# A change to a kernel

A Trainium2 kernel in raw Bass. Each change is traced through the code before it is run; then its result is given, and at the end why.

## The inputs

From the reference program:

~~~python
D_MODEL = 1024
BATCH = 1
SEQ = 512
DEPTH = 2
GRID_W = 64
CTX_LEN = 256
D_MIX = D_MODEL
D_RWKV = D_MIX // 4
RWKV_HEAD_DIM = 64
RWKV_HEADS = D_RWKV // RWKV_HEAD_DIM
DECAY_LORA = 64
ICL_LORA = 64
D_CONV = D_MIX // 4
CONV_WIDTH = 3
D_ATTN = D_MIX // 2
DIFF_HEAD_DIM = 64
DIFF_V_DIM = 2 * DIFF_HEAD_DIM
DIFF_HEADS = D_ATTN // DIFF_V_DIM
Q_BLOCK = 128
ROPE_THETA = 10000.0
ROPE_AXIS_DIM = DIFF_HEAD_DIM // 2
NORM_EPS = 1e-6
RWKV_GN_EPS = 64e-5
IN_SPLITS = (D_RWKV, D_RWKV, D_RWKV, DECAY_LORA, DECAY_LORA, ICL_LORA, ICL_LORA, D_RWKV,
             D_CONV, D_CONV, D_CONV, D_CONV,
             D_ATTN, D_ATTN, D_ATTN, D_ATTN)
D_IN = 4 * D_RWKV + 2 * DECAY_LORA + 2 * ICL_LORA + 4 * D_CONV + 4 * D_ATTN
CHUNK = 64
N_LEFT_CHUNKS = 8
BAND = (N_LEFT_CHUNKS + 1) * CHUNK
HEAD_DIM = 64
N_HEADS_A = 8
N_HEADS_B = 8
A_W = N_HEADS_A * HEAD_DIM
B_W = N_HEADS_B * HEAD_DIM
MIX_W = A_W + B_W
REL_CLIP = 256
LRU_WIDTH = D_MODEL
LRU_BLOCKS = 4
CONV_WIDTH_2 = 4
def setup_inputs(seed=0):
    out = dict(first_inputs(seed))
    for name, value in second_inputs(seed + 1).items():
        if name != "x":
            out[name + "_2"] = value
    return out
def setup_inputs(seed=0):
    import zlib
    import numpy as np
    out = dict(_drawn_inputs(seed))
    spreads = {}
    factors = {'rwkv_w_up': 5.761,
     'rwkv_ln_g': 3.906,
     'rwkv_ln_b': 30.235,
     'diff_subln_g': 2.734,
     'rg_b_a_2': 58.555,
     'rg_b_i_2': 27.394}
    for name, (base, spread) in spreads.items():
        noise = np.random.default_rng([zlib.crc32(name.encode()), seed]).standard_normal(out[name].shape)
        drawn = base * np.exp(spread * noise) if base else spread * noise
        out[name] = __import__('jax').numpy.asarray(drawn.astype(out[name].dtype))
    for name, factor in factors.items():
        out[name] = (out[name] * factor).astype(out[name].dtype)
    return out
~~~

## The kernel

This version passes the check below. Parts that the changes do not touch are left out, as marked.

~~~python
import itertools
import math
from contextlib import ExitStack
import numpy as np
import concourse.bass as bass
from concourse import mybir
ALU = mybir.AluOpType
ACT = mybir.ActivationFunctionType
AXX = mybir.AxisListType.X
F32 = mybir.dt.float32
F32R = mybir.dt.float32r
P = 128
D = 1024
NB = D // P
SEQ, CTX = 512, 256
TOK = SEQ + CTX
NT = TOK // P
DEPTH = 2
CH = 64
# ... lines 20 to 39 left out
def constant_columns():
    cols, parts = {}, []
    def put(name, a):
        cols[name] = (sum(p.shape[1] for p in parts), a.shape[1])
        parts.append(a.astype(np.float32))
# ... lines 45 to 52 left out
    for d in range(2):
        before = t[:, None] < s[None, :] if d == 0 else t[:, None] > s[None, :]
# ... lines 55 to 62 left out
    put("reset", np.tile(np.arange(TOK // CH * (CH + 1)) % (CH + 1) != 0, (P, 1)))
# ... lines 64 to 74 left out
def build_program(nc, t, out):
    with ExitStack() as ctx:
# ... lines 77 to 94 left out
        VC = place("VC", [P, 3, P])
# ... lines 96 to 100 left out
        mix = place("mix", [P, NB, TOK])
# ... lines 102 to 117 left out
        ident, headones, ones, ident2, pick = cc("ident"), cc("headones"), cc("ones"), cc("ident2"), cc("pick")
        PW = [ctx.enter_context(nc.psum_tensor(f"PW{i}", [P, 1024], F32)) for i in range(4)]
        def bank(i):
            return PW[i // 2][:, (i % 2) * 512:(i % 2) * 512 + 512]
# ... lines 122 to 127 left out
        class Signal:
            def __init__(self, name, total):
                self.sem, self.base = S(name), totals.get(name, 0)
                totals[name] = self.base + total
# ... lines 132 to 135 left out
        def add_stage(name, body, iters, ntok, rhs, outs):
            st = dict(name=name, body=body, iters=iters, ntok=ntok, rhs=rhs, outs=outs, U=len(body), no=len(outs))
# ... lines 138 to 151 left out
        def turns(st):
            n, lo = st["iters"], 1 if st["g0"] == 0 or "ready" in st or "ramp" in st or "first" in st else 0
# ... lines 154 to 168 left out
        def sp_stage(sp, st):
            def do(i, last):
                for u, (v, k0, kb, c0, cstep, o, first, fin) in enumerate(st["body"]):
                    g = i * st["U"] + (st["g0"] + u)
                    wait_pos(sp, S("w_split"), g - 1)
                    sp.dma_start(wraw[:, u % 2, 0:kb, :], v[:, k0:k0 + kb, bass.ds(i * cstep + c0, P)]) \
                        .then_inc(S(f"w_landed{u % 2}"), 16)
            run_turns(sp, st, do)
# ... lines 177 to 190 left out
        def split_and_evac(eng, which, part, st):
            def do(i, last):
                for u, desc in enumerate(st["body"]):
# ... lines 194 to 196 left out
                    if nxt is not None and not ("ramp" in st and isinstance(i, int) and i == 0 and u == 0):
                        part(eng, i, st, u + 1, nxt)
# ... lines 199 to 210 left out
        def pe_ramp(pe, st, ramp, accs, rhs, n):
            pe.wait_ge(S("w_split"), st["g0"] + 2)
            for k in range(8):
                if k == 7:
                    ramp.pe_sum(pe, 7)
                pe.wait_ge(*ramp.ready(k))
# ... lines 217 to 226 left out
        def pe_stage(pe, st):
            def do(i, last):
                if "ramp" in st and isinstance(i, int) and i == 0:
                    for _ in pe_ramp(pe, st, st["ramp"], [PW[o][:, 0:st["ntok"]] for o in range(2)], st["rhs"], st["ntok"]):
                        pass
                    return
                for u, (v, k0, kb, c0, cstep, o, first, fin) in enumerate(st["body"]):
# ... lines 234 to 241 left out
                    for s0, s1 in SEGS[st["ntok"]]:
                        acc = PW[o % 2][:, s0:s1]
                        for k in range(kb):
                            if "ready" in st and isinstance(i, int) and i == 0 and u == 0 and s0 == 0:
                                pe.wait_ge(*st["ready"](k))
# ... lines 247 to 252 left out
        class Dense:
            def __init__(self, name, units, rhs, ready=None):
                self.units, self.rhs, self.ready = units, rhs, ready
                self.ramp = sum(len(u["segs"]) for u in units[:2]) if ready else 0
# ... lines 257 to 282 left out
            def pe_ramp(self, e):
                rhi, rlo = self.rhs
                e.wait_ge(S("w_split"), self.st["g0"] + 2)
                for k in range(8):
                    e.wait_ge(*self.ready(k))
# ... lines 288 to 297 left out
                for _ in range(self.chunks(0) + self.chunks(1) - 8):
# ... lines 299 to 302 left out
            def sp(self, sp):
                sp_stage(sp, self.st)
            def pe(self, e):
                rhi, rlo = self.rhs
                g0 = self.st["g0"]
                if self.ready:
# ... lines 309 to 336 left out
            def act(self, a):
                for i, (u, j, s0, s1, last) in enumerate(self.segs):
                    for c in range(len(self.ks(i))):
                        if c == 0 and i:
                            self.evac(a, i - 1)
                        if c == 1 and j == 0 and not (self.ready and u == 0):
# ... lines 343 to 348 left out
            def dve(self, v):
                for i, (u, j, s0, s1, last) in enumerate(self.segs):
                    for c in range(len(self.ks(i))):
                        if c == 2 and j == 0 and not (self.ready and u == 0):
                            nxt = self.body[u + 1] if u + 1 < len(self.body) else self.st["next"]
# ... lines 354 to 359 stand in the diff
        def to(dest, func=ACT.Copy, ntok=None):
            def ev(eng, i, o, acc):
                n = acc.shape[1]
                d = dest[:, bass.ds(i * 2 + o, 1), 0:n].rearrange("p a n -> p (a n)")
# ... lines 364 to 383 left out
        assert all(CONST_AT[n_][0] < NEARLY for n_ in ("ident", "ones", "pick"))
# ... lines 385 to 396 left out
        def sp_rows(sp):
            def rows(i, at, ap, n):
                sp.dma_start(VR[at:at + n, i, :], ap).then_inc(S("vec_rows"), 16)
# ... lines 400 to 421 left out
            for n, key in (("mix_pre", "norm_mix_pre_2"), ("mix_post", "norm_mix_post_2"),
                           ("ffn_pre", "norm_ffn_pre_2"), ("ffn_post", "norm_ffn_post_2")):
                rows(2, b[n], t[key].rearrange("l (k p) -> (l k) p", p=P), 16)
            for l in range(DEPTH):
                sp.dma_start(lamb[:, l, :], t["diff_lambda"][l].rearrange("a b -> (a b)").unsqueeze(0)
                              .to_broadcast([P, 256])).then_inc(S("lam_rows"), 16)
        N_ROWS = 16 * (12 * DEPTH + 9)
        def sp_inputs(sp):
            for dst, src in ((const[:, 0:NEARLY], t["const"][:, 0:NEARLY]),
                             (crow[0:8, :], t["c"][0].rearrange("(k p) -> k p", p=P)),
                             (crow[8:16, :], t["c_ctx"].rearrange("(k p) -> k p", p=P))):
                sp.dma_start(dst, src).then_inc(S("first_inputs"), 16)
            for T in range(NT):
                src = t["x"][0, T * P:(T + 1) * P, :] if T < 4 else t["ctx"][0, (T - 4) * P:(T - 3) * P, :]
                sp.dma_start(xtok[:, T, :], src).then_inc(S(f"x_landed{T}"), 16)
            sp_rows(sp)
# ... lines 438 to 463 left out
        def pe_inputs(pe):
            pe.wait_ge(S("first_inputs"), 48)
            pe.transpose(bank(6)[:, 496:512], crow[0:16, :], ident[0:16, 0:16]).then_inc(S("c_cols"), 1)
            for r in range(2 * NT):
# ... lines 468 to 475 left out
                if r == 2 * NT - 3:
                    pe.wait_ge(S("vec_rows"), N_ROWS)
                    for i, n in ((0, LROWS), (1, LROWS), (2, B2ROWS)):
                        ins = pe.transpose(bank(6)[:, i * P:i * P + n], VR[0:n, i, :], ident[0:n, 0:n])
# ... lines 480 to 518 left out
        def dve_inputs(dve):
# ... lines 520 to 532 left out
            for T in range(NT):
# ... lines 534 to 536 left out
                if T < 2:
                    dve.tensor_copy(diag[:, T, 0, :], ident)
                dve.tensor_scalar(diag[:, T % 2, 1, :], ident, xroot[:, T:T + 1], None, ALU.mult) \
# ... lines 540 to 571 left out
        def dve_lambdas(dve):
# ... lines 573 to 582 left out
            E, A, Q, R, Z = (ltmp[:, i, :] for i in range(5))
# ... lines 584 to 654 left out
        def stream_phase(*sts, before=(), pe=None, dve=None, act=None):
            for what in ("ready", "first"):
                if before and what in before[-1]:
                    sts[0][what] = before[-1][what]
            def engine(which, stage, after):
                def run(e):
                    for part in before:
                        if which in part:
                            part[which](e)
                    for st in sts:
                        stage(e, st)
# ... lines 666 to 672 stand in the diff
            a.activation(work, sums, ACT.Ln, scale=1.0 / count, bias=eps)
            a.drain()
            return a.activation(dst, work, ACT.Exp, scale=-0.5)
        def squares_beside(name, m, place_at, make_stage):
            ring = place_at(f"msq_{name}", [P, 2, TOK], 0)
            total = place_at(f"msum_{name}", [P, TOK], 6 * K1)
# ... lines 679 to 687 left out
            def add(eng, i, o):
                w = st["ntok"]
                eng.wait_ge(S(f"evac_done{o % 2}"), i + (st["o0"] // 2 + 1))
                eng.tensor_tensor(total[:, 0:w], total[:, 0:w], ring[:, o, 0:w], ALU.add)
                eng.drain().then_inc(added.sem, 1)
            st["after"] = add
            def zero(v):
                v.memset(total[:], 0.0)
# ... lines 696 to 698 left out
            return st, total, dict(dve=zero, act=table)
# ... lines 700 to 703 left out
        def post_norm(name, m, total, ntok, gcol):
            segs = SEGS[ntok]
            _, root, rstd, tmp = norm_buffers("post" + name)
            summed, rooted, xnew = (Signal(f"post_{n_}", c) for n_, c in (("summed", 1), ("rooted", 1), ("x", NB)))
            def act(a):
                a.wait_ge(summed.sem, summed.at(1))
                inverse_root(a, rstd[:, 0:ntok], root[:, 0:ntok], PW[2][:, 0:ntok], D, epsc[:, 0:1]) \
                    .then_inc(rooted.sem, 1)
            def pe(e):
# ... lines 713 to 718 stand in the diff
                    for s, (s0, s1) in enumerate(segs):
                        v.scalar_tensor_tensor(out=tmp[:, b % 2, s0:s1], in0=m[:, b, s0:s1], scalar=gcol(b, s),
                                               in1=rstd[:, s0:s1], op0=ALU.mult, op1=ALU.mult)
                    if b:
# ... lines 723 to 728 left out
            return dict(pe=pe, act=act, dve=dve, xnew=xnew)
        def pre_norm(name, ntok, gcol, shift, xnew=None, into=None):
# ... lines 731 to 752 left out
                    ins.then_inc(rounded.sem, 1)
            def pe(e):
                for b in range(NB):
                    e.wait_ge(made.sem, made.at(b + 1))
# ... lines 757 to 762 stand in the diff
                    for s, (s0, s1) in enumerate(segs):
                        ins = v.scalar_tensor_tensor(out=to_lo[:, b, s0:s1], in0=tmp[:, b % 2, s0:s1], scalar=shift(b, s),
                                                     in1=to_hi[:, b, s0:s1].bitcast(F32), op0=ALU.add, op1=ALU.subtract)
# ... lines 766 to 777 left out
            return dict(pe=pe, act=act, dve=dve, ready=lambda k: (low_done.sem, low_done.at(k + 1)))
        class Ramp:
            def __init__(self, name, m, total, gpost, gpre, into):
                self.m, self.total, self.gpost, self.gpre, self.into = m, total, gpost, gpre, into
# ... lines 782 to 788 left out
                     ("pre_summed", NB), ("pre_rounded", NB), ("pre_low", NB), ("pre_rooted", 1)))
            def ready(self, k):
                return self.low.sem, self.low.at(k + 1)
            def halves(self, ap):
# ... lines 793 to 798 stand in the diff
                 .then_inc(self.summed.sem, 1)
            def act(self, a, st):
                a.wait_ge(self.summed1.sem, self.summed1.at(1))
                inverse_root(a, self.root1, self.work, self.halves(PW[2][:, 0:SEQ]), D, epsc[:, 0:1]).then_inc(self.rooted1.sem, 1)
# ... lines 803 to 833 left out
        def split_mix(ntok):
            hr, low_done = Signal("mix_rounded", NB), Signal("mix_low", NB)
            def act(a):
                for b in range(NB):
                    a.activation(hhi[:, b, 0:ntok], mix[:, b, 0:ntok], ACT.Copy).then_inc(hr.sem, 1)
            def dve(v):
                for b in range(NB):
                    v.wait_ge(hr.sem, hr.at(b + 1))
                    v.tensor_tensor(hlo[:, b, 0:ntok], mix[:, b, 0:ntok], hhi[:, b, 0:ntok].bitcast(F32),
                                    ALU.subtract).then_inc(low_done.sem, 1)
            return dict(act=act, dve=dve, ready=lambda k: (low_done.sem, low_done.at(k + 1)))
        def conv_mixer(l, full, before, late=None):
# ... lines 846 to 850 left out
            def put(j, func):
                return lambda a, s0, s1, acc: a.activation(cb[:, j, s0:s1], acc, func)
            units = [dict(w=kview(t["w_in"][l]), k0=0, kb=8, col=C_CONV + P * j, segs=SEGS[n],
                          evac=put(j, ACT.Silu if j >= 6 else ACT.Copy)) for hp in range(2) for j in (2 + hp, 4 + hp, hp, 6 + hp)]
            dense = Dense(f"conv{l}", units, (hhi, hlo), ready=before[-1]["ready"])
# ... lines 856 to 873 left out
            def dve_gated(v, hp):
                evacuated(v, 4 * hp + 2)
                v.tensor_tensor(y[:, 0:n], y[:, 0:n], cb[:, hp, 0:n], ALU.mult)
                v.drain()
                evacuated(v, 4 * hp + 3)
                v.tensor_tensor(mix[:, 2 + hp, 0:n], y[:, 0:n], cb[:, 6 + hp, 0:n], ALU.mult)
                v.drain()
            order = []
            for i in range(8):
                for c in range(dense.chunks(i)):
                    order.append(("unit", i))
                    if i in (2, 6) and c == 3:
                        order.append(("conv", i // 4))
                    if i == 4 and c == 3:
                        order.append(("gated", 0))
# ... lines 889 to 894 left out
            order.append(("unit", 8))
            if late:
                order.append(("turned", MFIRST + 7))
            order.append(("gated", 1))
            def pe_program(e):
                for part in before:
                    part["pe"](e)
                units_ = dense.pe(e)
                for name, i in order:
                    if name == "unit":
# ... lines 905 to 909 left out
            def act_program(a):
                for part in before:
                    part["act"](a)
                    if part is before[0] and not late:
                        hi_part(a, 0, dense.st, 1, dense.body[1])
                units_ = dense.act(a)
                for name, i in order:
                    if name == "unit":
# ... lines 918 to 920 left out
            def dve_program(v):
                if not late:
                    lo_part(v, 0, dense.st, 1, dense.body[1])
                for part in before:
                    part["dve"](v)
                units_ = dense.dve(v)
                for name, i in order:
                    if name == "unit":
# ... lines 929 to 931 left out
                    elif name == "gated":
                        dve_gated(v, i)
# ... lines 934 to 938 left out
            def sp_program(sp):
                for part in before:
                    if "sp" in part:
                        part["sp"](sp)
                dense.sp(sp)
            phase(f"conv{l}", sp=sp_program, pe=pe_program, act=act_program, dve=dve_program,
                  **({"pool": pool_inputs} if late else {}))
        def attention(l, full):
# ... lines 947 to 963 left out
            def put(dest, h):
                return lambda a, s0, s1, acc: a.activation(dest[:, h, s0:s1], acc, ACT.Copy)
            def ringed(dest, h, sig, count):
                def ev(a, s0, s1, acc):
                    if h >= 2 and s0 == 0:
                        a.wait_ge(sig.sem, sig.at(count))
# ... lines 970 to 979 left out
            for h in range(4):
                for j, (dest, c0, m) in enumerate(((q, C_AQ, n), (k, C_AK, TOK), (vch, C_AV, TOK))):
                    ev = ringed(dest, h, *((sc_, 2 * HS * (h - 1)), (sc_, 2 * HS * (h - 1)), (vt, 2 * (h - 1)))[j])
                    units.append(dict(w=w, k0=0, kb=8, col=c0 + P * h, segs=SEGS[m], evac=ev))
            for h in range(4):
                units.append(dict(w=w, k0=0, kb=8, col=C_AZ + P * h, segs=SEGS[n], evac=put(z, h)))
# ... lines 986 to 1009 left out
            def part(i, half):
                nk = keys(i)[1]
                return (range(0, min(4, nk)), range(4, nk))[half]
            def pe_turn(e, i, half):
                kts = part(i, half)
# ... lines 1015 to 1047 left out
            def pe_sums(e, h, is_ctx):
# ... lines 1049 to 1051 left out
                e.matmul(bank(7)[:, 0:w], ones, osb[:, 1, 0:w], start=True, stop=True).then_inc(osum.sem, 1)
# ... lines 1053 to 1139 left out
            for h in range(4):
                nxt = range(3 * (h + 1), 3 * (h + 2)) if h < 3 else range(12, 16)
                total = sum(dense.chunks(u) for u in nxt)
# ... lines 1143 to 1170 left out
            def pe_program(e):
# ... lines 1172 to 1186 left out
            def act_program(a):
# ... lines 1188 to 1206 left out
            def dve_program(v):
# ... lines 1208 to 1222 left out
            silu, gated = Signal("attn_silu", 4), Signal("attn_gated", 1)
# ... lines 1224 to 1227 left out
            def dve_gate(v):
# ... lines 1229 to 1231 left out
                v.drain().then_inc(gated.sem, 1)
            return dict(act=act_gate, dve=dve_gate, done=(gated.sem, gated.at(1)))
        def rwkv(l, full, gates):
# ... lines 1235 to 1273 left out
            def put(dest, o, func=ACT.Copy):
                def ev(a, s0, s1, acc):
                    if dest is lora and o == 0 and s0 == 0:
                        a.wait_ge(*gates["done"])
                    return a.activation(dest[:, o, s0:s1], acc, func)
                return ev
# ... lines 1280 to 1403 left out
            def engine(e, units_, jobs, first=None):
                if first:
                    first(e)
                for u in range(len(stream_units)):
                    for c in range(dense.chunks(u)):
                        next(units_, None)
                        for what, *args in jobs.get((u, c), ()):
                            what(e, *args)
                next(units_, None)
# ... lines 1413 to 1430 left out
            def count(name, n):
                return Signal(f"rw_{name}", n * NBATCH)
            decays, r_decays, ends, AR_made, BK_made = (count(n_, 2) for n_ in ("decays", "r_decays", "ends", "AR", "BK"))
            Lb, Lk, turned_ab, turned_kw = (count(n_, 1) for n_ in ("Lb", "Lk", "turned_ab", "turned_kw"))
            mb, mk, unit, xt, ab_out, kw_out = (count(n_, m_) for n_, m_ in (
# ... lines 1436 to 1469 left out
            def pe_p1(e, j, lv, d):
                if lv == 0:
                    wait(e, unit, 1, j, 1)
# ... lines 1473 to 1504 left out
            def pe_scores(e, j, i):
# ... lines 1506 to 1516 left out
                ins.then_inc((Lb, Lk)[i].sem, 1)
            def pe_turned(e, j, i):
# ... lines 1519 to 1531 left out
                for d in range(2):
                    for hp in range(2):
                        ins = e.transpose(bank(d)[:, 256 + hp * P:256 + (hp + 1) * P], BK[:, d, hp, 2 + i, :], ident)
# ... lines 1535 to 1559 left out
            def pe_own(e, j, step):
# ... lines 1561 to 1566 left out
                for hp, what, four in steps_of(step):
                    if what and not has_y(j):
                        continue
                    for part in range(2):
                        for d, pi, e_ in four:
                            re, rp, dh = half(e_), half(pi), 4 * d + 2 * hp + e_
                            vv = vtok[rp, T[d], (2 * hp + e_) * CH:(2 * hp + e_ + 1) * CH]
                            if what == 0:
                                l_, r_ = ((MBj[rp, dh, 2, :], AWj[rp, dh, 0, :]), (MKj[rp, dh, 0, :], vv))[part]
                            else:
                                l_, r_ = ((AWj[rp, dh, 0, :], MBj[rp, dh, 1, :]), (vv, MKj[rp, dh, 1, :]))[part]
                            ins = e.matmul(own_at(d, hp, pi, re, what), l_, r_, start=step + hp + what + part == 0,
                                           stop=step + hp + part == 3 and what == int(has_y(j)))
# ... lines 1580 to 1646 left out
            def keys_and_queries(g, j, d):
                s = tiles(j)[d]
                A, R = AR[:, d, :, 0, :], AR[:, d, :, R_of(j), :]
# ... lines 1650 to 1671 left out
            def dve_mask(v, j, i, e_):
                M = (MB, MK)[i][j % 2]
                wait(v, (Lb, Lk)[i], 1, j, 1)
# ... lines 1675 to 1677 left out
            def dve_unit(v, j):
                v.drain()
                L = MB[j % 2][:, :, 0, :]
                v.tensor_tensor(L, L, ident2.unsqueeze(1).to_broadcast([P, 8, CH]), ALU.add).then_inc(unit.sem, 1)
# ... lines 1682 to 1726 left out
            def dve_y(v, j, added):
                if added is y_own:
                    wait(v, own_out, 1, j, 1)
                if has_y(j):
                    for d in range(2):
                        s = tiles(j)[d]
                        y = mix[:, 0:2, s].rearrange("p h (i b) -> p h i b", i=2)
# ... lines 1734 to 1736 left out
            def slot(s):
                b, a = s - 1, s + 1
                for name, j, lv, d in (
# ... lines 1740 to 1742 left out
                        ("p23", s, 2, 0), ("y_own", b, 0, 0), ("ends", a, 0, 0), ("p23", s, 2, 1), ("p1", s, 3, 0), ("Lb", a, 0, 0),
                        ("mask_b", a, 0, 0), ("p1", s, 3, 1), ("mask_b", a, 1, 0), ("decayed", b, 0, 0), ("p23", s, 3, 0),
                        ("p23", s, 3, 1), ("p1", s, 4, 0), ("Lk", a, 0, 0), ("mask_k", a, 0, 0), ("p1", s, 4, 1),
                        ("chain", b, 0, 0), ("mask_k", a, 1, 0), ("state", b, 0, 0), ("p23", s, 4, 0), ("p23", s, 4, 1),
                        ("decayed", b, 1, 0), ("ab", a, 0, 0), ("p1", s, 5, 0), ("p1", s, 5, 1), ("unit", a, 0, 0),
                        ("ab_out", a, 0, 0), ("chain", b, 1, 0), ("state", b, 1, 0), ("y", b, 0, 0), ("p23", s, 5, 0),
                        ("p23", s, 5, 1), ("decays", a + 1, 0, 0), ("kw", a, 0, 0), ("r_decays", a + 1, 0, 0), ("kw_out", a, 0, 0)):
                    if 0 <= j < NBATCH:
# ... lines 1751 to 1756 stand in the diff
                    elif name == "p23":
                        pe_p23(e, j, lv, d)
                    elif name == "xa":
                        pe_xa(e, j)
# ... lines 1761 to 1763 left out
                        pe_own(e, j, lv)
                    elif name == "chain":
                        pe_chain(e, j, lv)
                    elif name in ("Lb", "Lk"):
# ... lines 1768 to 1773 stand in the diff
                for name, j, lv, d in program:
                    if name == "p23":
                        act_X(a, j, lv, d)
                    elif name == "xa_out":
# ... lines 1778 to 1791 left out
            def dve_scan(v):
# ... lines 1793 to 1795 left out
                for name, j, lv, d in program:
# ... lines 1797 to 1804 left out
                    elif name == "unit":
# ... lines 1806 to 1823 left out
            phase("rwkv chunks", pe=pe_scan, act=act_scan, dve=dve_scan, pool=pool_scan)
            y = mix[:, 0:2, :]
# ... lines 1826 to 1854 left out
            def act_high(a, b):
                if b < 2:
                    a.wait_ge(y_done.sem, y_done.at(b + 1))
                a.activation(hhi[:, b, 0:n], mix[:, b, 0:n], ACT.Copy).then_inc(rounded.sem, 1)
            def dve_low(v, b):
                v.wait_ge(rounded.sem, rounded.at(at_[b]))
                v.tensor_tensor(hlo[:, b, 0:n], mix[:, b, 0:n], hhi[:, b, 0:n].bitcast(F32), ALU.subtract).then_inc(low_done.sem, 1)
# ... lines 1862 to 1897 left out
            return dict(pe=pe_read, act=act_read, dve=dve_read, first=pe_first_unit)
        phase_of = {}
        before = []
        in_arena = lambda name, shape, off: arena(name, shape, off=48 * K1 + off)
        for l in range(DEPTH):
# ... lines 1903 to 1905 left out
            if l == 0:
                conv_mixer(l, full, [dict(sp=sp_inputs, pe=pe_inputs, act=act_inputs, dve=dve_inputs, ready=first_ready)],
                           late=True)
            else:
                conv_mixer(l, full, before + [pre_norm(f"{l}", TOK, v(0), v(1), before[0]["xnew"])])
# ... lines 1911 to 1913 left out
            st, total, zero = squares_beside(f"{l}", m, in_arena,
                                             lambda ev: plain(f"wout{l}", t["w_out"][l], 0, 8, n, (hhi, hlo), ev))
            stream_phase(st, before=[zero, read_out])
            if full:
                before = [post_norm(f"{l}", m, total, n, v(2))]
        b2 = lambda name, base=0: (lambda b: VC[:, 2, B2ROW[name] + base + b:B2ROW[name] + base + b + 1])
        def attn2(m, total, gpost):
# ... lines 1921 to 1924 left out
            mhi = place("mix2hi", [P, NB, SEQ], F32R, at=at_mix)
            mlo = place("mix2lo", [P, NB, SEQ], F32R, at=at_mix + 16 * K1)
# ... lines 1927 to 1953 left out
            g0, o0, nu = st["g0"], st["o0"], st["U"]
            ramp = Ramp("mix0", m, total, gpost, b2("mix_pre"), h2)
            def evacuated(o):
                return S(f"evac_done{o % 2}"), o0 // 2 + o // 2 + 1
            def pe_units(e):
                for half, _ in enumerate(pe_ramp(e, st, ramp, (bank(0), bank(1)), h2, SEQ)):
# ... lines 1960 to 1975 left out
            def act_units(a):
                for u in range(nu):
                    for kk in range(8):
                        if kk == 1 and u:
                            hi_part(a, 0, st, u + 1, body[u + 1] if u + 1 < nu else st["next"])
                        yield
            def dve_units(v):
# ... lines 1983 to 1985 left out
                for u in range(nu):
                    for kk in range(8):
                        if kk == 0 and u:
                            evac(u - 1)
                        if kk == 2 and u:
                            lo_part(v, 0, st, u + 1, body[u + 1] if u + 1 < nu else st["next"])
                        yield
                evac(nu - 1)
# ... lines 1994 to 2082 left out
            def act_out(a, tr):
                a.wait_ge(sg["pv"], tr + 1)
                a.activation(mhi[:, block_of(tr), :], bank(7), ACT.Copy).then_inc(sg["mixhi"], 1)
# ... lines 2086 to 2154 left out
            def dve_out(v, tr):
                v.wait_ge(sg["mixhi"], tr + 1)
                b = block_of(tr)
                v.tensor_tensor(mlo[:, b, :], bank(7), mhi[:, b, :].bitcast(F32), ALU.subtract).then_inc(sg["out"], 1)
# ... lines 2159 to 2169 left out
            order = [("unit", 0)] * (24 - HALF) + [("slot", -1, 1)] + [("unit", 0)] * HALF
            for s in range(STEPS + 3):
                for half in range(2):
                    order.append(("slot", s, half))
                    if s < STEPS - 4:
                        order += [("unit", 0)] * HALF
                    elif s == STEPS - 4 and half == 0:
                        order.append(("unit", 0))
            def merged(units, slot):
                def run(e):
                    todo = units(e)
                    for item in order:
                        if item[0] == "unit":
# ... lines 2183 to 2186 left out
            def pe_program(e):
                ramp.pe(e)
                merged(pe_units, pe_slot)(e)
            def act_program(a):
                ramp.act(a, st)
                merged(act_units, act_slot)(a)
            def dve_program(v):
                ramp.dve(v, st)
                merged(dve_units, dve_slot)(v)
            def sp_units(sp):
                for u, (v, k0, kb, c0, cstep, o, first, fin) in enumerate(body):
                    if u == 2:
                        sp.wait_ge(S("phase_end"), 3 * phase_of["attn2"])
                        sp.wait_ge(S("bias_stored"), 16)
                        src = bass.AP(fwdd.tensor, fwdd.offset, [[1, P], [LR, 8], [1, SEQ]])
                        sp.dma_start(bias[:, :, :], src).then_inc(S("bias_tile"), 16)
                    sp.wait_ge(S("w_split"), g0 + u - 1)
                    sp.dma_start(wraw[:, u % 2, 0:kb, :], v[:, k0:k0 + kb, c0:c0 + P]).then_inc(S(f"w_landed{u % 2}"), 16)
            def pool_program(pool):
# ... lines 2206 to 2208 left out
            phase("attention 2", sp=sp_units, pool=pool_program, pe=pe_program, act=act_program, dve=dve_program)
            return mhi, mlo
        def ffn(l, m, total, gpost):
# ... lines 2212 to 2216 left out
            ramp = Ramp(f"ffn{l}", m, total, gpost, b2("ffn_pre", 8 * l), (hhi, hlo))
# ... lines 2218 to 2226 left out
            def dve_gated(eng, i, o):
                if o == 0:
                    return
                eng.drain()
                eng.wait_ge(silu.sem, i + silu.at(1))
                eng.tensor_tensor(gb[:, 1, :], gb[:, 0, :], gb[:, 1, :], ALU.mult)
                eng.drain()
                hi = fhi[:, bass.ds(i, 1), :].rearrange("p a n -> p (a n)")
                eng.tensor_copy(hi, gb[:, 1, :])
                eng.drain()
                lo = flo[:, bass.ds(i, 1), :].rearrange("p a n -> p (a n)")
                eng.tensor_tensor(lo, gb[:, 1, :], hi.bitcast(F32), ALU.subtract)
                eng.drain()
            body = [(wg, 0, 8, 0, P, 0, True, True), (wu, 0, 8, 0, P, 1, True, True)]
            st_gu = add_stage(f"gateup{l}", body, FB, SEQ, (hhi, hlo), [("dve", ev_gate), ("dve", ev_up)])
            st_gu["ramp"], st_gu["after"], st_gu["after_act"] = ramp, dve_gated, act_silu
            def pe_program(e):
                ramp.pe(e)
                pe_stage(e, st_gu)
            def act_program(a):
                ramp.act(a, st_gu)
                split_and_evac(a, "act", hi_part, st_gu)
            def dve_program(v):
                ramp.dve(v, st_gu)
                split_and_evac(v, "dve", lo_part, st_gu)
            phase(f"gateup{l}", sp=lambda sp: sp_stage(sp, st_gu), pe=pe_program, act=act_program,
                  dve=dve_program)
# ... lines 2254 to 2259 left out
            st, total, zero = squares_beside(f"f{l}", m, in_arena2, lambda ev: add_stage(
                f"down{l}", body, NB // 2, SEQ, (fhi, flo), [("act", ev)] * 2))
            stream_phase(st, before=[zero])
            return m, total
        def recurrent(m, total, gpost):
# ... lines 2265 to 2269 left out
            xr, A, U, xc, gate, TH = (here_at(n_, j) for j, n_ in enumerate(("rgx", "rgA", "rgU", "rgxc", "rggate", "rgTH")))
            mlo, mhi = here_at("mix3lo", 0, F32R), here_at("mix3hi", 1, F32R)
            xcr, gm, p1, lns, lnd, mul, hs, gel, gp, mh, ml = (S(f"rg_{n_}") for n_ in (
                "xc", "mm", "gates", "logs", "logdiff", "mult", "hs", "gelu", "gated", "mixhi", "mixlo"))
            col = lambda name, i: VC[:, 2, B2ROW[name] + i:B2ROW[name] + i + 1]
            body, outs = [], []
            for u in range(16):
                body.append((w, 0, 8, 1024 + P * u if u < 8 else P * (u - 8), 0, u, True, True))
                def ev(eng, i, o, acc, u=u):
                    return ramp.scale(eng, xr[:, u, :] if u < 8 else gate[:, u - 8, :], acc)
                outs.append(("dve", ev))
            st = add_stage("rgxg", body, 1, SEQ, h2, outs)
            g0, o0, nu = st["g0"], st["o0"], st["U"]
            ramp = Ramp("mix1", m, total, gpost, b2("mix_pre", 8), h2)
            def evacuated(o):
                return S(f"evac_done{o % 2}"), o0 // 2 + o // 2 + 1
            def pe_units(e):
                for half, _ in enumerate(pe_ramp(e, st, ramp, (bank(0), bank(1)), h2, SEQ)):
# ... lines 2288 to 2303 left out
            def act_units(a):
                for u in range(nu):
                    for kk in range(8):
                        if kk == 1 and u:
                            hi_part(a, 0, st, u + 1, body[u + 1] if u + 1 < nu else st["next"])
                        yield
            def dve_units(v):
# ... lines 2311 to 2313 left out
                for u in range(nu):
                    for kk in range(8):
                        if kk == 0 and u:
                            evac(u - 1)
                        if kk == 2 and u:
                            lo_part(v, 0, st, u + 1, body[u + 1] if u + 1 < nu else st["next"])
                        yield
                evac(nu - 1)
# ... lines 2322 to 2346 left out
            def act_gates(a, b):
# ... lines 2348 to 2351 left out
                a.activation(TH[:, b, :], A[:, b, :], ACT.Tanh, scale=scl[:, 6, b:b + 1]).then_inc(p1, 1)
# ... lines 2353 to 2355 left out
            def act_logs(a, b):
# ... lines 2357 to 2359 left out
                a.activation(xr[:, b, :], TH[:, b, :], ACT.Ln, scale=2.0, bias=epsc[:, 3:4])
                a.activation(A[:, b, :], A[:, b, :], ACT.Exp, scale=scl[:, 6, 8 + b:9 + b])
                a.drain()
                a.activation(TH[:, b, :], TH[:, b, :], ACT.Ln, bias=1.0).then_inc(lns, 1)
            def dve_logs(v, b):
                v.wait_ge(lns, b + 1)
                v.tensor_tensor(TH[:, b, :], xr[:, b, :], TH[:, b, :], ALU.subtract).then_inc(lnd, 1)
            def act_mult(a, b):
                a.wait_ge(lnd, b + 1)
                a.activation(TH[:, b, :], TH[:, b, :], ACT.Exp, scale=0.5).then_inc(mul, 1)
            def dve_scan(v, b):
                v.wait_ge(mul, b + 1)
                v.tensor_tensor(U[:, b, :], U[:, b, :], TH[:, b, :], ALU.mult)
                v.drain()
                v.tensor_tensor_scan(TH[:, b, :], A[:, b, :], U[:, b, :], 0.0, ALU.mult, ALU.add).then_inc(hs, 1)
# ... lines 2375 to 2384 stand in the diff
            def dve_mixlo(v, b):
                v.wait_ge(mh, b + 1)
                v.tensor_tensor(mlo[:, b, :], TH[:, b, :], mhi[:, b, :].bitcast(F32), ALU.subtract).then_inc(ml, 1)
            beside = {}
            def put(at, *names):
                beside.setdefault(at, []).extend(names)
            for pair in range(4):
                put(16 * pair + 19, ("conv", pair))
            for b, at in enumerate((29, 33, 45, 49, 76, 81, 86, 91)):
                put(at, ("gates", b))
                put(at + 2, ("input", b))
            for first, at in ((0, 53), (4, 94)):
                for j in range(4):
                    put(at + 4 * j, ("logs", first + j))
# ... lines 2399 to 2413 stand in the diff
                for name, b in order:
                    if name == "unit":
                        next(dense, None)
                    elif name == "gates":
                        pe_gates(e, b)
            def act_program(a):
                ramp.act(a, st)
                dense = act_units(a)
                for name, b in order:
                    if name == "unit":
# ... lines 2424 to 2430 left out
                    elif name == "gelu":
                        act_gelu(a, b)
                    elif name == "mix":
                        act_mixhi(a, b)
            def dve_program(v):
                ramp.dve(v, st)
                dense = dve_units(v)
                for name, b in order:
                    if name == "unit":
# ... lines 2440 to 2442 left out
                    elif name == "input":
                        dve_input(v, b)
                    elif name == "logs":
                        dve_logs(v, b)
# ... lines 2447 to 2473 stand in the diff
        phase("last norm", **{e: last[e] for e in ("pe", "act", "dve")})
        otok = arena("otok", [P, 4, D])
        def pe_out(e):
            for T in range(4):
                if T >= 2:
                    e.wait_ge(S("out_rows"), T - 1)
                for b in range(NB):
                    ins = e.transpose(PW[T % 2][:, b * P:(b + 1) * P], xT[:, b, T * P:(T + 1) * P], ident)
# ... lines 2482 to 2486 left out
        def sp_out(sp):
            for T in range(4):
                sp.wait_ge(S("out_rows"), T + 1)
                sp.dma_start(out[0, T * P:(T + 1) * P, :], otok[:, T, :]).then_inc(S("out_stored"), 16)
            sp.wait_ge(S("out_stored"), 64)
        phase("output", sp=sp_out, pe=pe_out, dve=dve_out)
# ... lines 2493 to 2500 left out
        def _(sp):
            for ph in phases:
                if "sp" in ph:
                    ph["sp"](sp)
        @block.gpsimd
        def _(pool):
# ... lines 2507 to 2510 left out
        def _(pe):
            run(pe, "pe")
        @block.scalar
        def _(act):
            run(act, "act")
        @block.vector
        def _(dve):
# ... lines 2518 to 2523 left out
def kernel(**inputs):
# ... lines 2525 to 2532 left out
    _, table = constant_columns()
# ... lines 2534 to 2539 left out
~~~

## The check

Each version is built for the chip and then run in the instruction-level simulator with its race detector on. The run must end, and the outputs must be finite and agree with the reference within bounds. A version can fail by a data race, a semaphore race, a deadlock, NaN or inf, wrong values, a read of memory that it has not written, or a refusal by the build. The simulator fills memory that was never written with NaN and refuses most reads of bytes that still belong to an earlier tile.

## Change 1, to the kernel above

~~~diff
--- before.py
+++ after.py
@@ -354,6 +354,9 @@
                             if nxt is not None:
                                 lo_part(v, 0, self.st, u + 1, nxt)
                         yield
+        def spin(e, i, count):
+            for _ in range(count):
+                e.matmul(bank(i)[:, 0:P], ones, ident, start=True, stop=True)
         phases = []
         def phase(name, **engines):
             phases.append(engines)
@@ -666,7 +669,9 @@
                     if after:
                         after(e)
                 return run
-            phase(sts[0]["name"], sp=lambda sp: [sp_stage(sp, st) for st in sts], pe=engine("pe", pe_stage, pe),
+            more = {"pool": lambda pool: [part["pool"](pool) for part in before if "pool" in part]} \
+                if any("pool" in part for part in before) else {}
+            phase(sts[0]["name"], sp=engine("sp", sp_stage, None), **more, pe=engine("pe", pe_stage, pe),
                   act=engine("act", lambda e, st: split_and_evac(e, "act", hi_part, st), act),
                   dve=engine("dve", lambda e, st: split_and_evac(e, "dve", lo_part, st), dve))
         def inverse_root(a, dst, work, sums, count, eps):
@@ -713,6 +718,7 @@
                 for s0, s1 in segs:
                     ins = e.matmul(PW[2][:, s0:s1], ones, total[:, s0:s1], start=True, stop=True)
                 ins.then_inc(summed.sem, 1)
+                spin(e, 7, 24)
             def dve(v):
                 v.wait_ge(rooted.sem, rooted.at(1))
                 for b in range(NB):
@@ -757,6 +763,7 @@
                     for s0, s1 in segs:
                         ins = e.matmul(PW[3][:, s0:s1], ones, sq[:, b % 2, s0:s1], start=b == 0, stop=b == NB - 1)
                     ins.then_inc(summed.sem, 1)
+                spin(e, 5, 20)
             def dve(v):
                 def low(b):
                     v.wait_ge(rounded.sem, rounded.at(b + 1))
@@ -793,6 +800,7 @@
                 return ap.rearrange("p (a b) -> p a b", a=2)
             def pe(self, e):
                 e.matmul(PW[2][:, 0:SEQ], ones, self.total[:, 0:SEQ], start=True, stop=True).then_inc(self.summed1.sem, 1)
+                spin(e, 7, 24)
             def pe_sum(self, e, b):
                 e.wait_ge(self.squared.sem, self.squared.at(b + 1))
                 e.matmul(PW[3][:, 0:SEQ], ones, self.sq[:, b % 4, :], start=b == 0, stop=b == NB - 1) \
@@ -1751,6 +1759,7 @@
                         yield name, j, lv, d
             program = [item for s in range(-1, NBATCH + 1) for item in slot(s)]
             def pe_scan(e):
+                spin(e, 7, 20)
                 for name, j, lv, d in program:
                     if name == "p1":
                         pe_p1(e, j, lv, d)
@@ -1768,6 +1777,8 @@
                         pe_scores(e, j, name == "Lk")
                     elif name in ("ab", "kw"):
                         pe_turned(e, j, name == "kw")
+                    if j == 0 and name in ("Lb", "Lk", "ab"):
+                        spin(e, 7, 5)
             def act_scan(a):
                 act_decays(a, 0)
                 act_r_decays(a, 0)
@@ -2375,10 +2386,10 @@
             def act_gelu(a, b):
                 a.wait_ge(*evacuated(8 + b))
                 a.activation(gate[:, b, :], gate[:, b, :], ACT.Gelu_apprx_tanh).then_inc(gel, 1)
-            def dve_gated(v, b):
-                v.wait_ge(gel, b + 1)
-                v.drain()
-                v.tensor_tensor(TH[:, b, :], TH[:, b, :], gate[:, b, :], ALU.mult).then_inc(gp, 1)
+            def gated(e, b):
+                e.wait_ge(gel, b + 1)
+                e.wait_ge(hs, b + 1)
+                e.tensor_tensor(TH[:, b, :], TH[:, b, :], gate[:, b, :], ALU.mult).then_inc(gp, 1)
             def act_mixhi(a, b):
                 a.wait_ge(gp, b + 1)
                 a.activation(mhi[:, b, :], TH[:, b, :], ACT.Copy).then_inc(mh, 1)
@@ -2399,15 +2410,14 @@
                     put(at + 4 * j + 2, ("mult", first + j))
             put(119, *[("gelu", b) for b in range(6)])
             put(122, ("gelu", 6))
-            for b in range(6):
-                put(121 + b, ("gated", b))
+            for b in range(3):
                 put(122 + b, ("mix", b))
             order = []
             for u in range(nu):
                 for c in range(8):
                     order.append(("unit", u))
                     order += beside.get(8 * u + c, [])
-            order += [("unit", nu), ("gelu", 7), ("gated", 6), ("mix", 6), ("gated", 7), ("mix", 7)]
+            order += [("unit", nu), ("gelu", 7), ("mix", 3), ("gated", 6), ("mix", 4), ("gated", 7), ("mix", 5), ("mix", 6), ("mix", 7)]
             def pe_program(e):
                 ramp.pe(e)
                 dense = pe_units(e)
@@ -2447,27 +2457,30 @@
                     elif name == "mult":
                         dve_scan(v, b)
                     elif name == "gated":
-                        dve_gated(v, b)
+                        v.wait_ge(gp, b)
+                        gated(v, b)
                     elif name == "mix":
                         dve_mixlo(v, b)
             def pool_program(pool):
                 pool.wait_ge(S("phase_end"), 3 * phase_of["rg"])
                 pool.dma_start(wa[:], t["rg_w_a_2"][0].rearrange("n (k p) j -> p (n k) j", p=P)).then_inc(S("rg_w"), 16)
                 pool.dma_start(wi[:], t["rg_w_i_2"][0].rearrange("n (k p) j -> p (n k) j", p=P)).then_inc(S("rg_w"), 16)
+                for b in range(6):
+                    gated(pool, b)
             phase_of["rg"] = len(phases)
-            phase("rg", pool=pool_program, sp=lambda sp: sp_stage(sp, st), pe=pe_program, act=act_program, dve=dve_program)
-            return mhi, mlo
+            return mhi, mlo, dict(pool=pool_program, sp=lambda sp: sp_stage(sp, st), pe=pe_program, act=act_program,
+                                  dve=dve_program), lambda k: (ml, k + 1)
         mixed = attn2(m, total, lambda b: v(2)(b, 0))
         m0 = arena("mo0", [P, NB, SEQ], off=8 * K1)
         st, total, zero = squares_beside("b20", m0, in_arena, lambda ev: plain("wout2", t["attn_w_out_2"][0], 0, 8, SEQ,
                                                                                mixed, ev))
         stream_phase(st, before=[zero])
         m, total = ffn(0, m0, total, b2("mix_post"))
-        mixed = recurrent(m, total, b2("ffn_post"))
+        *mixed, rg_part, rg_ready = recurrent(m, total, b2("ffn_post"))
         m1 = arena("mo1", [P, NB, SEQ], off=24 * K1)
         st, total, zero = squares_beside("b21", m1, in_arena, lambda ev: plain("wout3", t["rg_w_out_2"][0], 0, 8, SEQ,
                                                                                mixed, ev))
-        stream_phase(st, before=[zero])
+        stream_phase(st, before=[rg_part, dict(zero, ready=rg_ready)])
         m, total = ffn(1, m1, total, b2("mix_post", 8))
         ffn_gain = b2("ffn_post", 8)
         last = post_norm("ffn1", m, total, SEQ, lambda b, s: ffn_gain(b))
~~~

### Trace

1. The hunks, in order.
- `spin(e, i, count)`: PE matmuls of `ones` by `ident` into columns 0:128 of bank i.
- `stream_phase`: `sp` now runs the `sp` entries of `before`; a `pool` entry is added if a part has one.
- `post_norm.pe`: 24 spins into bank 7. `pre_norm.pe`: 20 into bank 5. `Ramp.pe`: 24 into bank 7.
- `pe_scan`: 20 spins into bank 7 first, then 5 after each of Lb, Lk, ab with j == 0.
- `dve_gated` becomes `gated(e, b)`: the drain goes and a wait on `hs` comes in.
- `order`: gated 0..5 leave DVE; mix 0..2 sit at 122..124, the rest at the tail.
- `pool_program` runs gated 0..5; DVE runs 6 and 7 after `v.wait_ge(gp, b)`.
- `recurrent` returns its engine parts and a ready function; the wout3 stream phase absorbs them.

2. Operands of `spin`. `ones` and `ident` are constant columns in the part asserted to lie below `NEARLY`, and `pe_inputs` waits `first_inputs` 48 before any phase that spins. A product of 128 fp32 columns is 512 bytes, inside one 2 KiB bank. Nothing reads the result, so what matters is overlap with live bank contents and another engine's unordered access to the same bank.

3. `post_norm`: the sums lie in `PW[2][:, s0:s1]`, banks 4 and 5 for 768 tokens. ACT reads those while PE spins in bank 7, the upper half of `PW[3]`: different banks. `pre_norm` then writes `PW[3]` with `start=b == 0` on the same PE, and the Trainium skill states that matmuls start and complete in program order. The stale spin data is replaced by that first matmul.

4. `pre_norm`: can the bank 5 spin meet ACT's read of `PW[2][:, 0:ntok]` in `post_norm`? PE spins after `made.at(8)`. In the second layer, the input of the pre norm comes after `xnew`, which DVE makes after `v.wait_ge(rooted.sem, rooted.at(1))`, and `rooted` is raised by ACT's final Exp, after its read of PW[2]. The read is finished. The root that follows belongs to the sums in PW[3], banks 6 and 7, so bank 5 is clear.

5. `Ramp.pe`: the sum is in `PW[2][:, 0:SEQ]`, bank 4; `pe_sum` uses `PW[3][:, 0:SEQ]`, bank 6. Bank 7 is touched later by attention 2 through PE writes first (`act_out` reads `bank(7)` after `sg["pv"]`). The printed lines show no reader of bank 7 at the ramp.

6. `pe_scan`: Lb, Lk and ab with j == 0 come from `a = s + 1`, so s = -1, and all three fall in slot -1. There b = -2 and s = -1 are filtered by `0 <= j < NBATCH`; no chain, own, p1 or p23 is live yet. `pe_turned` writes `bank(d)[:, 256 + ...]`, banks 0 and 1. Does `pe_scores` put Lb or Lk into bank 7? Lines 1506 to 1516, which choose its bank, are left out. If it did, the spin would destroy scores that DVE masks; the printed lines do not show it. This remains the open item among the spins.

7. `gated` on Pool. Operands `TH[:, b, :]` and `gate[:, b, :]` are fp32 SBUF blocks, so the rule that GpSimd cannot touch PSUM is respected. Trip b = 0: `gel` ≥ 1 means gelu 0 wrote its gate block; `hs` ≥ 1 means the DVE scan wrote TH block 0. The "mult" items run first+j = 0..7 in order, the last at 94 + 12 + 2 = 108, so `hs` = b + 1 names block b. Trip b = 5 needs `gel` 6 (gelu 5, at 119) and `hs` 6. Different b touch different blocks, so no Pool instruction reads what an earlier one wrote.

8. The count on `gp`. Pool raises it 1..6. Could a DVE increment stand in for a Pool one? DVE waits `gp` ≥ 6 before block 6 and ≥ 7 before block 7, so DVE raises 6 to 7 only after every Pool increment. ACT's `act_mixhi(b)` wait for b + 1 therefore has one meaning at each value.

9. The dropped `v.drain()`. It covered TH from the DVE scan; `e.wait_ge(hs, b + 1)` now covers that for blocks 6 and 7, and the gate is covered by `gel`. `dve_mixlo` reads TH after `mh`, which ACT raises after `gp`, which the product raises on completion.

10. Overlays: `mlo` is slot 0, over `xr`; `mhi` is slot 1, over `A`. `mhi` block b is written after `gp` b + 1, hence after `hs` b + 1, hence after the scan read `A`. `mlo` block b is written by DVE, whose `dve_logs` read of `xr` fed `lnd`, then `mul`, then the scan behind `hs`, then `mh`: ordered.

11. Deadlock by order. At 122 ACT runs gelu 6, which needs unit 14 evacuated; DVE evacuates it at 120. Then ACT mix 0 waits Pool gated 0, already enabled by gelu 0 and scan 0. DVE mix 0 waits ACT mix 0. Tail: DVE evacuates unit 15, ACT does gelu 7 and mix 3 (`gp` 4 from Pool); DVE does mix 3, waits `gp` 6, gates block 6; ACT mix 4 needs only 5. DVE mix 4 follows, then gated 7 (`gel` 8 precedes it on ACT), then mix 5, 6, 7 with `gp` up to 8. Everything advances.

12. The merged phase. `phase_of["rg"] = len(phases)` is taken before wout3's phase is appended; no phase is appended between, so Pool's threshold `3 * phase_of["rg"]` still names the merged phase. `before[-1]` holds `ready`, so stage 0 peels turn 0 (`"ready" in st` gives lo = 1) and PE waits `ml` ≥ k + 1 for k = 0..7. `ml` implies `mh`, so both `mlo` and `mhi` block k exist.

13. PSUM at the seam. With k = 0, PE has only `ml` ≥ 1 and writes bank 0. DVE's mix 0 stands at 122, after the unit 14 evacuation at 120. Unit 15 is evacuated after "unit nu"; its bank is in left-out lines, though the ramp pairs `bank(0)` with `bank(1)`, and `pe_stage`'s accumulator waits are left out too. By the time of wout3's bank 2, all of `ml` 8 has been seen, so the recurrent work is finished.

14. SBUF at the seam. DVE's `zero` memset of `msum_b21` comes after mix 7, behind every Pool and ACT recurrent operation. ACT's evacuations into `m1` and the ring come after matmuls that waited `ml` 8. Weight halves: ACT passes mix 7 only after `gp` 8, which DVE raises after evacuating unit 15, so overwriting unit 15's weight buffer is ordered. `table`, on ACT, stands in left-out lines and cannot be checked, and it may run beside DVE's mix 7.

15. `sp` order: `sp_stage` for rgxg then for wout3, as the g counters require. Other `before` lists of `stream_phase` (`zero`, `read_out`) carry no `sp` or `pool`, so those phases are unaltered.

16. Weighing. No printed line yields a fault. The riskiest new access is Pool's in-place product on `TH`, closed by `e.wait_ge(hs, b + 1)` and `v.wait_ge(gp, b)`. Remaining doubt lies in unseen bank choices around bank 7 in the scan and in the left-out lines of `table`; a fault there would most likely show as a data race. The forecast is a pass.

Verdict before the run: it passes the check (chance of passing: 77 in 100).

### Result

The version passed the check. It also gave the right result on a Trainium2 chip.

## Why change 1 passed

A near version failed with a semaphore race:

~~~text
SemaphoreRace: DVE (I-21553) increments semaphore 200:rg_gated from 6 to 7 and is not ordered after Activation (I-17680)'s wait for it >= 5, which can be met by Pool (I-1218) (incremented it to 5) and also by this update: on hardware the wait may pass after either.
~~~

From that version to this one:

~~~diff
--- before.py
+++ after.py
@@ -2458,4 +2458,5 @@
                         dve_scan(v, b)
                     elif name == "gated":
+                        v.wait_ge(gp, b)
                         gated(v, b)
                     elif name == "mix":
~~~

The place that could most easily break is `rg_gated`, which now has two incrementing engines: Pool for blocks 0 to 5, DVE for 6 and 7. ACT's `a.wait_ge(gp, b + 1)` takes a count as proof that block b is done, so the increments must come in block order.

The line that keeps this is `v.wait_ge(gp, b)` before `gated(v, b)`. Block 6 on DVE needs `gp` at 6, so all six Pool increments have landed; block 7 needs 7. DVE's 6-to-7 update therefore cannot be what meets ACT's wait for 5.

The near version differs only by that line. There DVE's block 6 waits only `gel` and `hs`, plus, through DVE's mix 3, `gp` at 4. With Pool still in block 4, DVE could lift 4 to 5, and ACT could copy `TH` block 4 before the product. The message names this pair: DVE's increment, and Activation's wait for `>= 5`, which Pool's increment or DVE's can meet.

The deciding rule, that a wait must not be satisfiable by an unordered increment in place of one that it counts, comes from the message; the block order comes from the code.

The trace in hindsight. The forecast was right. Step 8 decided it: DVE waits `gp` at 6 and at 7, so each count has one meaning; step 9 gives what replaces the drain, `hs` and `gel`.

Recounted: the last "mult" at 94 + 12 + 2 = 108, unit 14 evacuated at 120, and slot -1 for j == 0 all stand.

Steps 5, 6, 13 and 14 rested on left-out lines: other users of bank 7, the bank of `pe_scores`, the accumulator waits and `table`. The run found no fault in those places; it does not show which lines order them.

To carry over. When increments of one counting semaphore are moved to a second engine, check that each increment of the later engine is ordered after the earlier engine's increments that a consumer's wait counts, or after that wait, wherever a consumer reads the count as block order.
